# A change to a kernel

A Trainium2 kernel in raw Bass. Each change is traced through the code before it is run; then its result is given, and at the end why.

## The inputs

From the reference program:

~~~python
D_MODEL = 1024
BATCH = 1
SEQ = 1024
DEPTH = 2
DEC_BATCH = 1
DEC_SEQ = 32
PAST_LEN = 512
CHUNK = 64
N_A = DEPTH // 2
N_B = DEPTH - N_A
GLA_HEADS = 4
GLA_DK = D_MODEL // 2 // GLA_HEADS
GLA_DV = D_MODEL // GLA_HEADS
GLA_GATE_RANK = 16
GLA_TAU = 16.0
MLA_HEADS = 8
NOPE_DIM = 128
ROPE_DIM = 64
V_DIM = 128
Q_RANK = 512
KV_RANK = 256
ROPE_THETA = 10000.0
Q_BLOCK = 128
D_FF = 2816
CONV_W = 3
EPS = 1e-6
kernel_name = "yoco_gla_mla_convglu_stream_step"
_drawn_inputs = setup_inputs
def setup_inputs(seed: int = 0) -> dict:
    key = jax.random.key(seed)
    ks = iter(jax.random.split(key, 40))
    def nrm(shape, scale=1.0):
        return scale * jax.random.normal(next(ks), shape, jnp.float32)
    def gain(shape):
        return 1.0 + nrm(shape, 0.02)
    dk, dv = GLA_HEADS * GLA_DK, GLA_HEADS * GLA_DV
    return {
        "x_prompt": nrm((BATCH, SEQ, D_MODEL)),
        "x_sample": nrm((DEC_BATCH, DEC_SEQ, D_MODEL)),
        "state_gla": nrm((N_A, DEC_BATCH, GLA_HEADS, GLA_DK, GLA_DV)),
        "state_ffn_conv": nrm((DEPTH, DEC_BATCH, CONV_W - 1, D_FF)),
        "cache_mla_ckv": nrm((DEC_BATCH, PAST_LEN, KV_RANK)),
        "cache_mla_kpe": nrm((DEC_BATCH, PAST_LEN, ROPE_DIM)),
        "norm_mix": gain((DEPTH, D_MODEL)),
        "norm_ffn": gain((DEPTH, D_MODEL)),
        "w_ffn_in": nrm((DEPTH, D_MODEL, 2 * D_FF), D_MODEL ** -0.5),
        "ffn_conv_w": nrm((DEPTH, CONV_W, D_FF), CONV_W ** -0.5),
        "ffn_conv_b": nrm((DEPTH, D_FF), 0.02),
        "w_ffn_out": nrm((DEPTH, D_FF, D_MODEL), 0.5 * D_FF ** -0.5),
        "w_gla_in": nrm((N_A, D_MODEL, 2 * dk + 2 * dv), D_MODEL ** -0.5),
        "w_gla_a1": nrm((N_A, D_MODEL, GLA_GATE_RANK), D_MODEL ** -0.5),
        "w_gla_a2": nrm((N_A, GLA_GATE_RANK, dk), GLA_GATE_RANK ** -0.5),
        "b_gla_a": nrm((N_A, dk), 0.1),
        "gla_out_norm": gain((N_A, GLA_DV)),
        "w_gla_out": nrm((N_A, dv, D_MODEL), 0.5 * dv ** -0.5),
        "w_mla_dq": nrm((N_B, D_MODEL, Q_RANK), D_MODEL ** -0.5),
        "mla_q_norm": gain((N_B, Q_RANK)),
        "w_mla_uq": nrm((N_B, Q_RANK, MLA_HEADS * (NOPE_DIM + ROPE_DIM)), Q_RANK ** -0.5),
        "mla_qn_norm": gain((N_B, NOPE_DIM)),
        "mla_qp_norm": gain((N_B, ROPE_DIM)),
        "w_mla_out": nrm((N_B, MLA_HEADS * V_DIM, D_MODEL), 0.5 * (MLA_HEADS * V_DIM) ** -0.5),
        "kv_stream_norm": gain((D_MODEL,)),
        "w_mla_dkv": nrm((D_MODEL, KV_RANK + ROPE_DIM), D_MODEL ** -0.5),
        "mla_kv_norm": gain((KV_RANK,)),
        "w_mla_ukv": nrm((KV_RANK, MLA_HEADS * (NOPE_DIM + V_DIM)), KV_RANK ** -0.5),
        "mla_kn_norm": gain((NOPE_DIM,)),
        "mla_kp_norm": gain((ROPE_DIM,)),
    }
def setup_inputs(seed=0):
    import zlib
    import numpy as np
    out = dict(_drawn_inputs(seed))
    spreads = {}
    factors = {'cache_mla_kpe': 3.42,
     'ffn_conv_b': 6.778,
     'gla_out_norm': 8.0,
     'mla_q_norm': 8.0,
     'mla_qn_norm': 8.0,
     'mla_qp_norm': 30.233,
     'kv_stream_norm': 2.774,
     'mla_kv_norm': 3.056,
     'mla_kn_norm': 8.0,
     'mla_kp_norm': 9.134}
    for name, (base, spread) in spreads.items():
        noise = np.random.default_rng([zlib.crc32(name.encode()), seed]).standard_normal(out[name].shape)
        drawn = base * np.exp(spread * noise) if base else spread * noise
        out[name] = __import__('jax').numpy.asarray(drawn.astype(out[name].dtype))
    for name, factor in factors.items():
        out[name] = (out[name] * factor).astype(out[name].dtype)
    return out
~~~

## The kernel

This version passes the check below. Parts that the changes do not touch are left out, as marked.

~~~python
from contextlib import ExitStack
import numpy as np
import concourse.bass as bass
from concourse import mybir
F32 = mybir.dt.float32
F32R = mybir.dt.float32r
U32 = mybir.dt.uint32
ALU = mybir.AluOpType
ACT = mybir.ActivationFunctionType
AX = mybir.AxisListType
P = 128
D = 1024
KD = D // P
SEQ, DEC, PAST = 1024, 32, 512
T = SEQ + DEC
TC = T // 3
NCH = T // TC
EPS = 1e-6
GH, DK, DV, GRANK = 4, 128, 256, 16
GRP = 128
NG = SEQ // GRP
LEVELS = (64, 32, 16, 8, 4, 2, 1)
TAU = 16.0
MH, NOPE, ROPE, QR, KVR = 8, 128, 64, 512, 256
NKEY = SEQ + PAST + DEC
KC = NKEY // 4
KT = 13
MP = MH // 2
SCALE = float(NOPE + ROPE) ** -0.5
# ... lines 30 to 35 left out
CW = GW - 2
WC = 2048
TOK = [(t * P, P) for t in range(NG)] + [(SEQ, DEC)]
R_MIX, R_FFN, R_KVS, R_GON, R_BA, R_QN, R_KVN, R_KN, R_QNN, R_QP, R_KP = \
# ... lines 40 to 42 left out
def constants():
# ... lines 44 to 46 left out
    for m in range(P):
        half, first, r = ROPE // 2, m // ROPE * ROPE, m % ROPE
# ... lines 49 to 61 left out
def build(nc, A, O):
    ctx = ExitStack()
    with ctx:
        base = (nc.sbuf_base + 31) // 32 * 32
        def at(name, shape, col, dt=F32):
            return nc.alloc_sbuf_tensor_at(name, shape, dt, offset=base + 4 * col)
        xT = at("xT", [P, KD, T], 0)
        H = KD * T
# ... lines 70 to 72 left out
        W = H + 2 * KD * T
# ... lines 74 to 77 left out
        SM = R + 18272
# ... lines 79 to 83 left out
        epsc = at("epsc", [P, 1], SM + 7 * P + 448)
# ... lines 85 to 133 left out
        M4 = R + 6 * NKEY + 2 * T
        cqr = at("cqr", [P, 4, T], M4)
        X4 = M4 + 4 * T
        cst = at("cst", [P, 4, KVR], X4)
        kq = at("kq", [P, T], X4)
        kpe = nr
        CP = KVR + ROPE
        ost = [at("ost0", [P, 3, CP], X4), at("ost1", [P, 3, CP], W + 1024), at("ost2", [P, 3, CP], W + 5120)]
        cqh = at("cqh", [P, 4, T], H, F32R)
# ... lines 143 to 156 stand in the diff
        kvl = [at(f"kvl{i}", [P, KVW], KVL_AT[i], F32R) for i in range(2)]
        kvraw = [at(f"kvraw{i}", [P, KVW], KVL_AT[i]) for i in range(2)]
        uqh = [at(f"uqh{i}", [P, UQW], UQ_AT[i], F32R) for i in range(2)]
        uql = [at(f"uql{i}", [P, UQW], UQL_AT[i], F32R) for i in range(2)]
        uqraw = [at(f"uqraw{i}", [P, UQW], UQL_AT[i]) for i in range(2)]
        K_AT, KL_AT = (W + 2048 - NKEY, H), (W + 4096, H + NKEY)
        Q_AT = (R + 2 * NKEY + KT * P, H + 2 * NKEY)
        V_AT = (R + 2 * NKEY, H + 2 * NKEY + 2 * T)
        P_AT = (R + 2 * NKEY + KT * P + 2 * T, H + 2 * NKEY + 2 * T + KT * P)
# ... lines 166 to 187 left out
        ps = ctx.enter_context(nc.psum_tensor("ps", [P, 8, 512], F32))
        flat = ps[:, :, :].rearrange("p b n -> p (b n)")
        sems = {}
        def S(name):
            if name not in sems:
                sems[name] = ctx.enter_context(nc.semaphore(name))
            return sems[name]
# ... lines 195 to 200 left out
        def act_split(act, c, cols, bufs=None):
# ... lines 202 to 204 left out
            act.activation(hi[:, 0:cols], raw[:, 0:cols], ACT.Copy).then_inc(S("w_hi"), 1)
        def pool_split(pool, c, cols, bufs=None):
            slot, n, loads, _ = c
            hi, raw, lo = bufs or (whi[slot], wraw[slot], wlo[slot])
            pool.wait_ge(S("w_hi"), n + 1)
            pool.tensor_tensor(lo[:, 0:cols], raw[:, 0:cols],
                               hi[:, 0:cols].bitcast(F32), ALU.subtract).then_inc(S("w_lo"), 1)
        def sp_load(sp, c, parts):
            for dst, src in parts:
                sp.dma_start(dst, src).then_inc(S(f"w_loaded{c[0]}"), 16)
# ... lines 215 to 227 left out
        A_BANKS, B_BANKS, C_BANKS = (0, 1, 2), (3, 4, 5), (6, 7)
        def tc(j):
            return slice(j * TC, (j + 1) * TC)
        PIECES = [(0, 0, TC, 0), (1, 0, TC, TC), (2, 0, SEQ - 2 * TC, 2 * TC), (2, SEQ - 2 * TC, DEC, SEQ + 2)]
        POOL_LO = 4
        RING = 6
        def ring_row(q, k):
            return (7 * q + k) % RING
        def norm_square_act(act, n, j, k, blocks):
            q = NCH * (n - 1) + j
            act.wait_ge(S("down_added"), 2 + 24 * (blocks - 1) + KD * j + k + 1)
            row = RING + 2 + q % 2
            if k < 7:
                row, before = ring_row(q, k), 7 * q + k - RING
                if before >= 0:
                    act.wait_ge(S("sq_added"), 6 * (before // 7) + max(before % 7, 1))
            elif j == 2:
                act.wait_ge(S("sum_mm"), NCH * n + 1)
            act.activation(sq_of[n][:, row, :], xT[:, k, tc(j)], ACT.Square).then_inc(S("sq"), 1)
        def norm_add_pool(pool, n, j, k):
            q, buf = NCH * (n - 1) + j, sq_of[n]
            total = buf[:, RING + q % 2, :]
            pool.wait_ge(S("sq"), 8 * q + k + 1)
# ... lines 251 to 256 left out
        def norm_act(act, n, m, blocks, split=None):
            def sq(j, ks):
# ... lines 259 to 277 left out
        def norm_root_act(act, n, j):
            act.wait_ge(S("sum_mm"), NCH * n + j + 1)
            act.activation(nr[:, tc(j)], ps[:, j, 0:TC], ACT.Ln, bias=epsc[:, 0:1],
                           scale=1.0 / D).then_inc(S("norm_ln"), 1)
            act.wait_ge(S("norm_ln"), NCH * n + j + 1)
            act.activation(nr[:, tc(j)], nr[:, tc(j)], ACT.Exp, scale=-0.5).then_inc(S("norm_root"), 1)
        def x_root_act(act, j):
# ... lines 285 to 288 left out
            act.activation(ps[:, j, 0:TC], ps[:, j, 0:TC], ACT.Exp, scale=-0.5).then_inc(S("norm_root"), 1)
        def norm_sum_pe(pe, n, j):
            q = NCH * (n - 1) + j
            pe.wait_ge(S("sq_added"), 6 * q + 6)
            pe.wait_ge(S("sq"), 8 * q + 8)
# ... lines 294 to 297 left out
        def norm_h_dve(dve, n, row, j, k):
# ... lines 299 to 304 left out
            dve.scalar_tensor_tensor(h32[:, k, tc(j)], xT[:, k, tc(j)], par[:, 0, row + k:row + k + 1],
# ... lines 306 to 311 left out
        def norm_out_dve(dve, n, m, row, chunks=range(NCH)):
            for j in chunks:
# ... lines 314 to 321 stand in the diff
                    norm_h_dve(dve, n, row, 0, i - 15)
                if i >= 21:
                    norm_lo_dve(dve, m, 0, [i - 21 + POOL_LO])
                if after is not None:
                    after(dve, i)
            norm_lo_dve(dve, m, 0, [KD - 1])
            norm_out_dve(dve, n, m, row, [1, 2])
        def norm_hi_act(act, m, j, k):
            act.wait_ge(S("h32"), KD * (NCH * m + j) + k + 1)
            act.activation(hh[:, k, tc(j)], h32[:, k, tc(j)], ACT.Copy).then_inc(S("h_hi"), 1)
# ... lines 332 to 366 left out
        def down_pe(pe, c, before, a_hi, a_lo, bufs=None, ready=None, banks=C_BANKS,
                    after=None, by_chunk=True):
# ... lines 369 to 372 left out
            for i in range(KD * NCH):
# ... lines 374 to 376 left out
                if len(banks) == 2 or i >= 2:
                    pe.wait_ge(S("down_added"), before + i + 3 - len(banks))
# ... lines 379 to 385 left out
        def down_add(dve, before, i, j, m, banks):
            dve.wait_ge(S("down_mm"), before + i + 1)
            dve.tensor_tensor(xT[:, m, tc(j)], xT[:, m, tc(j)], ps[:, banks[i % len(banks)], 0:TC], ALU.add)\
               .then_inc(S("down_added"), 1)
        def down_dve(dve, before, banks=C_BANKS, by_chunk=True):
# ... lines 391 to 393 left out
        def sums_after(pe, n):
            def after(i):
# ... lines 396 to 440 left out
        def pe_ffn_start(pe, c, F, n, m, b0):
            wv = w_views(c[0], 0, KD, 2 * P)
            pe.wait_ge(S("w_lo"), c[1] + 1)
            for j in range(NCH):
                for part, banks in enumerate((A_BANKS, B_BANKS)):
                    if part == 1 and j == 0:
                        pe.wait_ge(S("down_added"), 2 + 24 * b0)
# ... lines 448 to 471 left out
        def pe_down_ffn(pe, c, before, grp_tiles, par_, after=None, by_chunk=True):
# ... lines 473 to 475 left out
        def pe_ffn(pe, layer, c0, b0, n, m):
# ... lines 477 to 491 left out
            pe_down_ffn(pe, chunk(c0 + 3 * NFG - 1), 24 * (b0 + NFG - 1), F0 + NF, 0,
                        after=(lambda i: y_pe(pe, i - 14) if 14 <= i < 23 else None) if layer
                        else sums_after(pe, 2), by_chunk=layer == 0)
        def act_ffn_e(act, layer, nxt, F, f, q, par_, gpar):
# ... lines 496 to 508 left out
            act.activation(fahi[:, gpar, par_, :], fa32[:, gpar, par_, :], ACT.Copy).then_inc(S("a_hi"), 1)
# ... lines 510 to 526 left out
        def dve_ffn_e(dve, layer, F, f, par_, gpar):
            cv = par[:, 1 + layer, :]
            src, dst = fg[:, par_, :], fc[:, par_, 0:CW]
# ... lines 530 to 603 left out
        def z_bank_free(who, j, h):
# ... lines 605 to 607 left out
            elif u >= 2:
                before = u - 2 if j < 2 else u - 4
# ... lines 610 to 629 left out
        def pe_gla_head(pe, h, banks, after=None):
# ... lines 631 to 662 left out
            for g in range(NG):
                cols = slice(g * GRP, (g + 1) * GRP)
# ... lines 665 to 737 left out
        STATE_BANKS = (3, 4)
# ... lines 739 to 761 left out
        def act_gla_qk(act, n, i, j):
            act.wait_ge(S("qk_mm"), n)
            act.activation(gq[:, i, tc(j)], ps[:, (A_BANKS, B_BANKS)[i][j], 0:TC], ACT.Copy,
                           scale=DK ** -0.5 if i == 0 else 1.0).then_inc(S("qk_sb"), 1)
# ... lines 766 to 772 left out
        def act_gla_start(act):
# ... lines 774 to 780 left out
            def z_abs(j, h):
# ... lines 782 to 784 left out
                act.activation(zab[h][:, tc(j)], ps[:, Z_BANKS[j][h], 0:TC], ACT.Abs,
                               bias=par[:, 0, R_BA + h:R_BA + h + 1]).then_inc(S("z_abs"), 1)
# ... lines 787 to 821 left out
        def act_gla_head(act, h):
# ... lines 823 to 870 left out
            for j in range(NCH):
                act.wait_ge(S("o_sum_mm"), h * NCH + j + 1)
                act.activation(gq[:, 0, tc(j)], ps[:, B_BANKS[j], 0:TC], ACT.Ln, bias=epsc[:, 0:1],
                               scale=1.0 / DV).then_inc(S("o_ln"), 1)
                act.wait_ge(S("o_ln"), h * NCH + j + 1)
                act.activation(gq[:, 0, tc(j)], gq[:, 0, tc(j)], ACT.Exp, scale=-0.5).then_inc(S("o_root"), 1)
            def ga_hi(j):
                act.wait_ge(S("ga32"), h * NCH + j + 1)
                act.activation(gahi[:, :, tc(j)], go[:, :, tc(j)], ACT.Copy).then_inc(S("ga_hi"), 1)
# ... lines 880 to 904 left out
        def dve_gla_head(dve, h, final):
# ... lines 906 to 973 left out
            for g in range(NG + 1):
                dve.wait_ge(S("state_mm"), h * 9 + g + 1)
                src = ps[:, STATE_BANKS[g % 2], 0:DV]
                if g == 0:
                    dve.tensor_copy(gS[:, 0, :], src).then_inc(S("state"), 1)
# ... lines 979 to 1063 left out
        def pool_gla_head(pool, h):
            slot, n, _, _ = gc(h, 2)
            pool.wait_ge(S("w_hi"), n + 1)
            for q in range(4):
                cols = slice(q * WC // 4, (q + 1) * WC // 4)
# ... lines 1069 to 1108 left out
        MLA_N = (KVR, P, 2 * P, 2 * P)
        MLA_ROW = (R_KVS, R_KVS, R_MIX + KD, R_MIX + KD)
        def scale_dve(dve, i):
# ... lines 1112 to 1114 left out
            for k in range(KD):
                v = wraw[slot][:, k * n:(k + 1) * n]
                row = MLA_ROW[i] + k
# ... lines 1118 to 1122 left out
        def split_scaled_act(act, i):
            slot, cols = (C_MLA + i) % 2, KD * MLA_N[i]
            act.wait_ge(S("mla_scaled"), i + 1)
            act.activation(whi[slot][:, 0:cols], wraw[slot][:, 0:cols], ACT.Copy).then_inc(S("w_hi"), 1)
        def prep_units(p):
            parts = {"k0": 4, "k1": 4, "ks0": 4, "ks1": 4, "q0": 3, "q1": 3, "qs0": 3, "qs1": 3, "p": 3, "ps": 3, "r": 3}
# ... lines 1129 to 1135 stand in the diff
                    units += [(p, "v", 0, j) for j in (range(4) if name == "va" else range(4, 7))]
                else:
                    kind, hp = name.rstrip("01"), int(name[-1]) if name[-1] in "01" else 0
                    units += [(p, kind, hp, j) for j in range(parts[name])]
            return units
        def prep_all():
            out, late = [], []
            for p in range(MP):
# ... lines 1144 to 1148 left out
        PREP = prep_all()
# ... lines 1150 to 1179 left out
        def split_kv_act(act, p):
            act.wait_ge(S(f"kv_loaded{p % 2}"), 64 * (p // 2 + 1))
            act.activation(kvh[p % 2][:, :], kvraw[p % 2][:, :], ACT.Copy).then_inc(S("up_hi"), 1)
        def split_uq_act(act, p):
            act.wait_ge(S(f"uq_loaded{p % 2}"), 64 * (p // 2 + 1))
            act.activation(uqh[p % 2][:, :], uqraw[p % 2][:, :], ACT.Copy).then_inc(S("up_hi"), 1)
# ... lines 1186 to 1192 left out
                .then_inc(S("up_lo"), 1)
        def unit_cols(kind, j):
            size = KC if kind[0] == "k" else TC
# ... lines 1196 to 1203 stand in the diff
                n = 2 * p + hp
                return normed((n - 1) // 2, "k", (n - 1) % 2) if n else 0
            n = Q_USERS.index((p, kind, hp))
            return normed(*Q_USERS[n - 1]) if n else 0
        NORMS = [u[:3] for u in PREP if u[1] in ("ks", "qs", "ps") and u[3] == LAST[u[1]]]
        def normed(p, kind, hp):
            return NORMS.index((p, kind[0] + "s", hp)) + 1
        def pe_unit(pe, i):
            p, kind, hp, j = PREP[i]
# ... lines 1213 to 1247 left out
            elif kind == "r":
                if j == 0:
                    pe.wait_ge(S("normed"), normed(p, "p", 0))
                last = pe.matmul(ps[:, bank, 0:TC], rot[:, :], pw[:, tc(j)], start=True, stop=True)
            else:
                wait_taken(pe, (p, kind[0], hp, j))
                cols = unit_cols(kind, j)
# ... lines 1255 to 1257 left out
        def act_unit(act, i):
            p, kind, hp, j = PREP[i]
            if ON_DVE[i]:
                return
            bank, cols = unit_bank(i), unit_cols(kind, j)
            src = ps[:, bank, 0:cols.stop - cols.start]
            act.wait_ge(S("unit_mm"), i + 1)
            if kind in "kqp":
                if j == 0:
                    if buffer_before(p, kind, hp):
                        act.wait_ge(S("normed"), buffer_before(p, kind, hp))
# ... lines 1269 to 1278 stand in the diff
            act.activation(sq_buf(kind)[:, cols], src, ACT.Ln, bias=epsc[:, 0:1], scale=1.0 / rows)\
               .then_inc(S("unit_act"), 1)
            if j == LAST[kind]:
                wait_taken(act, PREP[i])
                width = NKEY if kind == "ks" else T
                act.activation(sq_buf(kind)[:, 0:width], sq_buf(kind)[:, 0:width], ACT.Exp, scale=-0.5)\
                   .then_inc(S("root"), 1)
        def dve_unit(dve, i):
            p, kind, hp, j = PREP[i]
            bank = unit_bank(i)
            if kind == "v":
# ... lines 1290 to 1292 left out
                src = ps[:, bank, :].rearrange("p (t h v) -> p h t v", t=2, h=2)
# ... lines 1294 to 1298 left out
            elif kind == "r":
                v = pw[:, tc(j)]
# ... lines 1301 to 1304 left out
                dve.tensor_tensor(v, v, cos[:, 0, tc(j)], ALU.mult).then_inc(S("rope_cos"), 1)
                wait_taken(dve, PREP[i])
                dve.wait_ge(S("rope_cos"), p * NCH + j + 1)
# ... lines 1308 to 1314 stand in the diff
                                         ALU.mult, ALU.mult).then_inc(S("normed"), 1)
        def load_k(sp, h):
            sp.dma_start(akraw[h % 2][:, :], A["s_k"][h]).then_inc(S(f"head_loaded{h % 2}"), 16)
        def load_q(sp, h):
            sp.dma_start(aqraw[h % 2][:, :], A["s_q"][h]).then_inc(S(f"head_loaded{h % 2}"), 16)
# ... lines 1320 to 1333 left out
        def sp_prep(sp, p):
# ... lines 1335 to 1341 left out
            if p + 1 < MP:
                weights(p + 1)
            def k_out(hp):
                sp.wait_ge(S("normed"), normed(p, "k", hp))
# ... lines 1346 to 1352 stand in the diff
            def v_out():
                wait_taken(sp, (p, "v", 0, 6))
                for hp in range(2):
                    sp.dma_start(A["s_v"][2 * p + hp][:, 0:(KT - 1) * P], vst[:, hp, 0:KT - 1, :].rearrange("p t v -> p (t v)"))\
                      .then_inc(S("v_left"), 16)
                    sp.dma_start(A["s_v"][2 * p + hp][0:DEC, (KT - 1) * P:KT * P], vst[0:DEC, hp, KT - 1, :])\
# ... lines 1359 to 1365 left out
            else:
                v_out()
                if p == MP - 1:
                    wait_unit(sp, (p, "k", 1, 3))
                    sp.wait_ge(S("k_left0"), 16)
                    sp.wait_ge(S("q_left"), 16)
# ... lines 1372 to 1380 left out
            if p == MP - 1:
# ... lines 1382 to 1386 left out
                sp.wait_ge(S("k_left0"), 16 * MP)
                load_p(sp, 1)
            q_out(1)
        ATT = [(t * P, P, 0, P * (t + 1)) for t in range(NG)] + [(SEQ, DEC, SEQ, PAST + DEC)]
        UP = [0, 1, 2, 8, 3, 4, 5, 6, 7]
        STEPS = [(h, t) for h in range(MH) for t in (UP if h % 2 else UP[::-1])]
        NS = len(STEPS)
        def key_tiles(t):
            q0, m, k0, nk = ATT[t]
            return [(k0 + i * P, min(P, nk - i * P)) for i in range((nk + P - 1) // P)]
        ROUNDS = [-(-len(key_tiles(t)) // 4) for _, t in STEPS]
        ROUND_END = [sum(ROUNDS[:s + 1]) for s in range(NS)]
        def round_tiles(s, r_):
            n = len(key_tiles(STEPS[s][1]))
            per = -(-n // ROUNDS[s])
            return range(per * r_, min(n, per * r_ + per))
# ... lines 1403 to 1414 stand in the diff
            return [w[p % 2][:, :].rearrange("p (k n) -> p k n", k=2) for w in (moh, mol)]
        def pe_pair_tile(pe, p, i, bank):
            m, j = tile_of(i, True)
            o = p % 2
            for k in range(2):
                last = mm3(ps[:, bank, 0:TC], [v[:, k, m * P:(m + 1) * P] for v in mo_view(p)],
                           (oh[o][:, k, tc(j)], ol[o][:, k, tc(j)]), k == 0, k == 1)
# ... lines 1422 to 1427 stand in the diff
        SPLITS += [("mo", MP - 1)]
        def wait_split(who, part, kind, n):
            who.wait_ge(S(f"att_{part}"), SPLITS.index((kind, n)) + 1)
        def pe_att(pe):
            def free(*banks):
                for u in range(len(PREP) - 8, len(PREP)):
                    if unit_bank(u) in banks:
                        pe.wait_ge(S(TAKEN[u][0]), TAKEN[u][1])
            def score(s):
# ... lines 1437 to 1440 left out
                q0, m, k0, nk = ATT[t]
                if s % 9 == 0:
                    wait_split(pe, "lo", "q", h)
                    wait_split(pe, "lo", "p", h)
# ... lines 1445 to 1454 left out
            def turn(s):
                t = STEPS[s][1]
                q0, m, k0, nk = ATT[t]
# ... lines 1458 to 1473 left out
            def weigh(s):
                h, t = STEPS[s]
                q0, m, k0, nk = ATT[t]
# ... lines 1477 to 1479 left out
                if s >= 1:
                    pe.wait_ge(S("o_lo"), s)
                tiles = key_tiles(t)
                for i, (kk0, n) in enumerate(tiles):
                    last = pe.matmul(ps[:, 6, 0:m], av[h % 2][0:n, kk0 // P, :], aPT[s % 2][0:n, i, 0:m],
                                     start=(i == 0), stop=(i == len(tiles) - 1))
# ... lines 1486 to 1519 stand in the diff
            act.activation(akh[h % 2][:, :], akraw[h % 2][:, :], ACT.Copy).then_inc(S("att_hi"), 1)
        def q_split(act, h):
            act.wait_ge(S(f"head_loaded{h % 2}"), 64 * (h // 2 + 1))
            act.activation(aqh[h % 2][:, :], aqraw[h % 2][:, :], ACT.Copy).then_inc(S("att_hi"), 1)
        def p_split(act, h):
            act.wait_ge(S(f"head_loaded{h % 2}"), 64 * (h // 2 + 1))
            act.activation(aph[h % 2][:, :], apraw[h % 2][:, :], ACT.Copy).then_inc(S("att_hi"), 1)
        def act_att(act):
            act.wait_ge(S("rope_sum"), NCH * MP)
            act.wait_ge(S("k_left0"), 16 * MP)
            act.wait_ge(S("k_left1"), 16 * MP)
            for s in range(NS + 2):
                if 1 <= s <= NS:
                    t = STEPS[s - 1][1]
                    m = ATT[t][1]
                    for r_ in range(ROUNDS[s - 1]):
# ... lines 1536 to 1540 left out
                        buf, bank = aPT[(s - 1) % 2], 4 + g % 2
# ... lines 1542 to 1544 left out
                        src = ps[:, bank, 0:nt * P].rearrange("p (k q) -> p k q", q=P)
                        act.activation(buf[:, i0:i0 + nt, 0:m], src[:, :, 0:m], ACT.Copy).then_inc(S("probsT"), 1)
                if s < NS:
                    h, t = STEPS[s]
                    q0, m, k0, nk = ATT[t]
# ... lines 1550 to 1552 left out
                    act.activation(aP[s % 2][0:m, 0:nk], flat[0:m, 1024 * (s % 2):1024 * (s % 2) + nk], ACT.Exp,
                                   bias=nb[0:m, s % 2:s % 2 + 1], scale=SCALE,
                                   accum_out=ls[0:m, s % 2:s % 2 + 1]).then_inc(S("exp"), 1)
                if s >= 2:
                    h, t = STEPS[s - 2]
                    q0, m, k0, nk = ATT[t]
                    p = h // 2
                    act.wait_ge(S("att_mm"), s - 1)
                    if (s - 2) % 18 == 0 and p >= 2:
                        act.wait_ge(S("down_mm"), fill_before(p - 1))
                    act.activation(oh[p % 2][:, h % 2, q0:q0 + m], ps[:, 6, 0:m], ACT.Copy).then_inc(S("o_hi"), 1)
                if s < NS:
                    h, t = STEPS[s]
                    if h + 1 < MH:
                        if s % 9 == 3:
                            head_split(act, h + 1)
                        if s % 9 == 4:
# ... lines 1570 to 1576 stand in the diff
                            act.wait_ge(S("down_mm"), fill_before(p - 1))
                        act.activation(moh[p % 2][:, :], moraw[p % 2][:, :], ACT.Copy).then_inc(S("att_hi"), 1)
# ... lines 1579 to 1585 stand in the diff
                if s < NS:
                    h, t = STEPS[s]
                    q0, m, k0, nk = ATT[t]
# ... lines 1589 to 1592 left out
                        dve.memset(flat[0:64, c0 + nk - 64:c0 + nk], MASKED).then_inc(S("masked"), 1)
                        dve.wait_ge(S("masked"), sum(t_ < NG for _, t_ in STEPS[:s + 1]))
                    dve.tensor_reduce(mx[0:m, two], flat[0:m, c0:c0 + nk], AX.X, ALU.max).then_inc(S("max"), 1)
# ... lines 1596 to 1601 stand in the diff
                    dve.wait_ge(S("rl"), s + 1)
                    dve.tensor_scalar(aP[s % 2][0:m, 0:nk], aP[s % 2][0:m, 0:nk], rl[0:m, two],
                                      None, ALU.mult).then_inc(S("probs"), 1)
                if s >= 2:
                    h, t = STEPS[s - 2]
                    q0, m, k0, nk = ATT[t]
                    o = h // 2 % 2
                    dve.wait_ge(S("o_hi"), s - 1)
# ... lines 1610 to 1616 stand in the diff
                                "mo": (mol, moraw, moh)}[kind]
                wait_split(pool, "hi", kind, n)
                pool.tensor_tensor(out[n % 2][:, :], raw[n % 2][:, :], hi[n % 2][:, :].bitcast(F32), ALU.subtract)\
                    .then_inc(S("att_lo"), 1)
        def sp_att(sp):
            sp.wait_ge(S("rope_sum"), NCH * MP)
            load_mo(sp, 0)
# ... lines 1624 to 1629 stand in the diff
                load_v(sp, h)
                if h % 2 == 0:
                    sp.wait_ge(S("down_mm"), fill_before(h // 2 - 1))
                    load_mo(sp, h // 2)
            sp.wait_ge(S("scores"), 9 * (MH - 1))
# ... lines 1635 to 1637 left out
        def pe_mla(pe):
            pe.wait_ge(S("w_lo"), C_MLA + 1)
            wv = w_views(C_MLA % 2, 0, KD, KVR)
            for j in range(NCH):
                for i in range(2):
# ... lines 1643 to 1647 left out
                    if j == NCH - 1:
                        last.then_inc(S("ckv_mm"), 1)
# ... lines 1650 to 1663 left out
            last.then_inc(S("ckv_mm"), 1)
            pe.wait_ge(S("cache_loaded"), 16 * 5)
            pe.wait_ge(S("down_added"), 2 + 24 * B_MLA)
# ... lines 1667 to 1693 left out
            def out_turn(t):
# ... lines 1695 to 1703 left out
                pe.transpose(ps[0:n, bank, KVR:CP], kpe[0:ROPE, t0:t0 + n], ident[0:ROPE, 0:ROPE]).then_inc(S("out_mm"), 1)
            for i in range(4):
# ... lines 1706 to 1708 left out
                if i == 0:
                    pe.wait_ge(S("ckv_root"), 1)
# ... lines 1711 to 1746 left out
        def act_mla(act):
            split_scaled_act(act, 1)
            for i in range(2):
                act.wait_ge(S("ckv_mm"), i + 1)
                for j in range(NCH):
                    bank = (A_BANKS, B_BANKS)[i][j]
                    act.activation(cqr[:, 2 + i, tc(j)], ps[:, bank, 0:TC], ACT.Copy)
                    last = act.activation(cqr[:, i, tc(j)], ps[:, bank, 0:TC], ACT.Square)
                last.then_inc(S("ckv_sb"), 1)
            split_scaled_act(act, 2)
            act.wait_ge(S("kpe_mm"), 1)
            act.wait_ge(S("h32"), KD * NCH * 3)
# ... lines 1759 to 1764 stand in the diff
                   .then_inc(S("latent_hi"), 1)
            act.wait_ge(S("cache_mm"), 3)
            act.activation(kph[:, SEQ:SEQ + PAST], ps[:, A_BANKS[0], 0:PAST], ACT.Copy)
            act.activation(khl[0:ROPE, SEQ:SEQ + PAST], ps[0:ROPE, A_BANKS[0], 0:PAST], ACT.Copy)\
# ... lines 1769 to 1779 stand in the diff
            for j in range(NCH):
                last = act.activation(kq[:, tc(j)], ps[:, A_BANKS[j], 0:TC], ACT.Ln,
                                      bias=epsc[:, 0:1], scale=1.0 / ROPE)
            last.then_inc(S("kpe_root"), 1)
            act.wait_ge(S("kpe_root"), 1)
            act.activation(kq[:, :], kq[:, :], ACT.Exp, scale=-0.5).then_inc(S("kpe_root"), 1)
# ... lines 1786 to 1804 left out
            act.activation(khl[0:ROPE, SEQ + PAST:NKEY], kpe[0:ROPE, SEQ:T], ACT.Copy).then_inc(S("latent_hi"), 1)
# ... lines 1806 to 1813 left out
            for i in (0, 2):
                act.wait_ge(S("cq_sb"), i + 1)
                act.activation(cqs[:, i, :], cqr[:, i, :], ACT.Square).then_inc(S("cq_sq"), 1)
# ... lines 1817 to 1820 left out
            for j in range(NCH):
                act.activation(cqs[:, 0, tc(j)], ps[:, B_BANKS[j], 0:TC], ACT.Ln, bias=epsc[:, 0:1],
                               scale=1.0 / QR).then_inc(S("cq_ln"), 1)
            for j in range(NCH):
                act.wait_ge(S("cq_ln"), j + 1)
                last = act.activation(cqs[:, 0, tc(j)], cqs[:, 0, tc(j)], ACT.Exp, scale=-0.5)
            last.then_inc(S("cq_ln"), 1)
            act.wait_ge(S("outs_left"), 128)
            for u in range(4, len(PREP)):
                act_unit(act, u)
# ... lines 1831 to 1837 stand in the diff
                    split_kv_act(act, p + 1)
                if p + 1 < MP and (kind, hp, j) == (second, 0, 2):
                    split_uq_act(act, p + 1)
                if PREP[u] == (MP - 1, "qs", 0, 2):
# ... lines 1842 to 1845 left out
        def dve_mla(dve):
            for i in (1, 2):
                scale_dve(dve, i)
            for r_ in range(3):
                dve.wait_ge(S("latent_hi"), r_ + 1)
                cached = slice(SEQ, SEQ + PAST)
                src, hi, lo = (ps[:, C_BANKS[r_], 0:PAST], chi[:, r_, cached], clo[:, r_, cached]) if r_ < 2 else \
                    (ps[ROPE:P, A_BANKS[0], 0:PAST], kph[ROPE:P, cached], khl[ROPE:P, cached])
                dve.tensor_tensor(lo, src, hi.bitcast(F32), ALU.subtract).then_inc(S("latent_lo"), 1)
            scale_dve(dve, 3)
            dve.wait_ge(S("ckv_root"), 2)
# ... lines 1857 to 1879 left out
            for i in (1, 3):
                dve.wait_ge(S("cq_sb"), i + 1)
                dve.tensor_tensor(cqs[:, i, :], cqr[:, i, :], cqr[:, i, :], ALU.mult).then_inc(S("cq_sq_dve"), 1)
            dve.wait_ge(S("cq_ln"), 4)
            for i in range(4):
                dve.scalar_tensor_tensor(cqr[:, i, :], cqr[:, i, :], par[:, 0, R_QN + i:R_QN + i + 1],
                                         cqs[:, 0, :], ALU.mult, ALU.mult).then_inc(S("cq_normed"), 1)
# ... lines 1887 to 1894 left out
        def pool_mla(pool):
# ... lines 1896 to 1907 left out
            for i in range(2):
                pool.wait_ge(S("cq_hi"), i + 1)
                pool.wait_ge(S("cq_normed"), 4)
# ... lines 1911 to 1916 left out
        def sp_mla(sp):
# ... lines 1918 to 1921 left out
            sp.wait_ge(S("down_added"), 2 + 24 * B_MLA)
# ... lines 1923 to 1930 left out
            for i in range(2):
                sp.wait_ge(S(("ckv_mm", "kpe_mm")[i]), (2, 1)[i])
# ... lines 1933 to 1942 left out
            sp.dma_start(O["ckv_sample"][0], ost[2][0:DEC, 2, 0:KVR]).then_inc(S("outs_left"), 16)
            sp.dma_start(O["kpe_sample"][0], ost[2][0:DEC, 2, KVR:CP]).then_inc(S("outs_left"), 16)
# ... lines 1945 to 1958 left out
        def y_pe(pe, u):
            t, half, _, _ = Y_UNITS[u]
            t0, n = TOK[t]
            pe.wait_ge(S("down_added"), 2 + 24 * (B_FFN1 + NFG - 1) + 12 * (half + 1))
# ... lines 1963 to 1974 left out
        def _(sp):
            def x_load(tiles):
                for t in tiles:
                    t0, n = TOK[t]
                    src = A["x_prompt"][0, t0:t0 + n, :] if t < NG else A["x_sample"][0]
                    sp.dma_start(xs[0:n, t, :], src).then_inc(S(f"x_loaded{t // 3}"), 16)
# ... lines 1981 to 1988 left out
            def row(tile, r, src):
                n, w = src.shape
                sp.dma_start(prow[r:r + n, tile, 0:w], src).then_inc(S("rows"), 16)
# ... lines 1992 to 2024 left out
            for t, half, name, count in Y_UNITS:
                t0, n = TOK[t]
                cols = slice(half * 512, (half + 1) * 512)
                sp.wait_ge(S(name), count)
                dst = O["y_prompt"][0, t0:t0 + n, cols] if t < NG else O["y_sample"][0, :, cols]
                sp.dma_start(dst, ys[0:n, t, cols]).then_inc(S("y_left"), 16)
# ... lines 2031 to 2045 left out
        def _(act):
# ... lines 2047 to 2070 left out
            act.activation(zah[:, :], za[:, :], ACT.Copy).then_inc(S("za_sb"), 1)
# ... lines 2072 to 2080 left out
            for u, place, src in y_copies("y_sb_a"):
                act.wait_ge(S("y_mm"), u + 1)
                act.activation(place, src, ACT.Copy).then_inc(S("y_sb_a"), 1)
# ... lines 2084 to 2162 left out
def kernel(**inputs):
# ... lines 2164 to 2166 left out
    arrays, A, O = {}, {}, {}
# ... lines 2168 to 2170 left out
    for name, a in arrays.items():
        A[name] = nc.dram_tensor(name, a.shape, mybir.dt.from_np(a.dtype), kind="ExternalInput").ap()
    for name, shape in OUTPUTS:
        O[name] = nc.dram_tensor("out_" + name, shape, F32, kind="ExternalOutput").ap()
    for name, shape in SCRATCH:
        A[name] = nc.dram_tensor(name, shape, F32, kind="Internal").ap()
# ... lines 2177 to 2179 left out
~~~

## The check

Each version is built for the chip and then run in the instruction-level simulator with its race detector on. The run must end, and the outputs must be finite and agree with the reference within bounds. A version can fail by a data race, a semaphore race, a deadlock, NaN or inf, wrong values, a read of memory that it has not written, or a refusal by the build. The simulator fills memory that was never written with NaN and refuses most reads of bytes that still belong to an earlier tile.

## Change 1, to the kernel above

~~~diff
--- before.py
+++ after.py
@@ -143,14 +143,15 @@
         cql = at("cql", [P, 4, T], H + 4 * T, F32R)
         cqs = at("cqs", [P, 4, T], H + 4 * T)
         HL = H + 8 * T
+        KVW, UQW = 2 * 512, 4 * 384
         kw = [at(f"kw{i}", [P, NKEY], HL + i * NKEY) for i in range(2)]
         ksq = at("ksq", [P, NKEY], HL + 2 * NKEY)
         vst = at("vst", [P, 2, KT, P], M4)
         qw = at("qw", [P, T], M4 + 2 * KT * P)
+        qw_last = at("qw_last", [P, T], W - UQW - T)
         qsq = at("qsq", [P, T], M4 + 2 * KT * P + T)
         pw = at("pw", [P, T], M4 + 2 * KT * P + 2 * T)
         arp = at("arp", [P, TC], W + 7680)
-        KVW, UQW = 2 * 512, 4 * 384
         KV_AT, KVL_AT = (W, W + 2560), (W + 4096, W + 6656)
         UQ_AT, UQL_AT = (W + 1024, W - 2 * UQW), (W + 5120, W - UQW)
         kvh = [at(f"kvh{i}", [P, KVW], KV_AT[i], F32R) for i in range(2)]
@@ -314,8 +315,8 @@
                 for k in range(KD):
                     norm_h_dve(dve, n, row, j, k)
                 norm_lo_dve(dve, m, j)
-        def down_norm_dve(dve, before, n, m, row, banks, after=None):
-            for i in range(KD * NCH):
+        def down_norm_dve(dve, before, n, m, row, banks, after=None, first=0):
+            for i in range(first, KD * NCH):
                 j, k = i // KD, i % KD
                 down_add(dve, before, i, j, k, banks)
                 if 0 <= i - 15 < KD:
@@ -1129,7 +1130,7 @@
             if p == 0:
                 order = ["k0", "ks0", "k1", "ks1", "q0", "va", "qs0", "vb", "p", "ps", "q1", "r", "qs1"]
             else:
-                order = ["k0", "va", "ks0", "p", "k1", "ps", "vb", "q0", "ks1", "qs0", "r", "q1", "qs1"]
+                order = ["k0", "va", "ks0", "p", "k1", "ps", "vb", "q0", "r", "ks1", "qs0", "q1", "qs1"]
             units = []
             for name in order:
                 if name[0] == "v":
@@ -1196,8 +1197,10 @@
             return slice(j * size, (j + 1) * size)
         def sq_buf(kind):
             return ksq if kind[0] == "k" else qsq
-        def unit_buf(kind, hp):
-            return kw[hp] if kind[0] == "k" else qw if kind[0] == "q" else pw
+        def unit_buf(p, kind, hp):
+            if kind[0] == "q":
+                return qw_last if (p, hp) == (MP - 1, 1) else qw
+            return kw[hp] if kind[0] == "k" else pw
         Q_USERS = [u[:3] for u in PREP if u[1] in "qp" and u[3] == 0]
         def buffer_before(p, kind, hp):
             if kind == "k":
@@ -1269,10 +1272,10 @@
                     if kind == "k" and p:
                         act.wait_ge(S(f"k_left{hp}"), 16 * p)
                     if kind == "q" and 2 * p + hp:
-                        act.wait_ge(S("q_left"), 16 * (2 * p + hp))
+                        act.wait_ge(S("q_left"), 16 * (2 * p + hp - ((p, hp) == (MP - 1, 1))))
                     if kind == "p" and p:
                         act.wait_ge(S("p_left"), 16 * p)
-                act.activation(unit_buf(kind, hp)[:, cols], src, ACT.Copy)
+                act.activation(unit_buf(p, kind, hp)[:, cols], src, ACT.Copy)
                 act.activation(sq_buf(kind)[:, cols], src, ACT.Square).then_inc(S("unit_act"), 1)
                 return
             rows = ROPE if kind == "ps" else P
@@ -1308,7 +1311,7 @@
                 dve.tensor_tensor(v, v, arp[:, :], ALU.add).then_inc(S("rope_sum"), 1)
             elif kind in ("ks", "qs", "ps") and j == LAST[kind]:
                 row = {"ks": R_KN, "qs": R_QNN, "ps": R_QP}[kind]
-                buf, sq = unit_buf(kind, hp), sq_buf(kind)
+                buf, sq = unit_buf(p, kind, hp), sq_buf(kind)
                 dve.wait_ge(S("root"), normed(p, kind, hp))
                 width = NKEY if kind == "ks" else T
                 dve.scalar_tensor_tensor(buf[:, 0:width], buf[:, 0:width], par[:, 0, row:row + 1], sq[:, 0:width],
@@ -1346,7 +1349,7 @@
                 sp.dma_start(A["s_k"][2 * p + hp], kw[hp][:, :]).then_inc(S(f"k_left{hp}"), 16)
             def q_out(hp):
                 sp.wait_ge(S("normed"), normed(p, "q", hp))
-                sp.dma_start(A["s_q"][2 * p + hp], qw[:, :]).then_inc(S("q_left"), 16)
+                sp.dma_start(A["s_q"][2 * p + hp], unit_buf(p, "q", hp)[:, :]).then_inc(S("q_left"), 16)
             def p_out():
                 sp.wait_ge(S("rope_sum"), NCH * (p + 1))
                 sp.dma_start(A["s_p"][p], pw[:, :]).then_inc(S("p_left"), 16)
@@ -1403,12 +1406,22 @@
         def round_at(s, r_):
             return ROUND_END[s] - ROUNDS[s] + r_
         FILL = [0, 0, 1, 1, 1, 2, 2, 2, 2, 2, 2, 2, 2, 2, 1, 1, 1, 0]
+        LAST_FILL = 5
         def fill_tiles(s):
-            if s < 18 or s >= NS:
+            if s == NS:
+                return range(0, 3)
+            if s == NS + 1:
+                return range(3, LAST_FILL)
+            if s < 18:
                 return range(0)
             at = s % 18
             first = sum(FILL[:at])
             return range(first, first + FILL[at])
+        def fill_part(s, place):
+            tiles = fill_tiles(s)
+            if s >= NS:
+                return tiles if place == 0 else range(0)
+            return tiles[place:place + 1]
         def fill_before(p):
             return 24 * (B_MLA + p)
         def mo_view(p):
@@ -1422,6 +1435,8 @@
             last.then_inc(S("down_mm"), 1)
         FILL_BANK = (7,)
         LAST_BANKS = (7, 4, 5, 6)
+        def last_bank(i):
+            return LAST_BANKS[(i - LAST_FILL) % len(LAST_BANKS)]
         SPLITS = []
         for h in range(MH):
             SPLITS += [("k", h), ("q", h), ("p", h)] + ([("mo", h // 2 - 1)] if h and h % 2 == 0 else [])
@@ -1486,34 +1501,33 @@
                 last.then_inc(S("att_mm"), 1)
             def fill(s, place):
                 p = s // 18 - 1
-                for i in fill_tiles(s)[place:place + 1]:
+                for i in fill_part(s, place):
                     if i == 0:
-                        pe.wait_ge(S("o_lo"), 18 * (p + 1))
+                        pe.wait_ge(S("o_lo"), 18 * (p + 1) if s < NS else NS - 9 + 3)
                         wait_split(pe, "lo", "mo", p)
                     pe.wait_ge(S("down_added"), 2 + fill_before(p) + i)
                     pe_pair_tile(pe, p, i, 7)
             for s in range(NS + 2):
                 if s < NS:
                     score(s)
+                if s >= NS:
+                    fill(s, 0)
                 if 1 <= s <= NS:
                     turn(s - 1)
-                fill(s, 0)
+                if s < NS:
+                    fill(s, 0)
                 if s >= 2:
                     weigh(s - 2)
                 fill(s, 1)
             before = fill_before(MP - 1)
             after = sums_after(pe, 3)
-            wait_split(pe, "lo", "mo", MP - 1)
-            for i in range(KD * NCH):
+            for i in range(LAST_FILL, KD * NCH):
                 if i % KD == 0:
                     pe.wait_ge(S("o_lo"), NS - 9 + (3, 7, 9)[i // KD])
-                if i == LAST_BANKS.index(6):
+                if last_bank(i) == 6:
                     pe.wait_ge(S("o_lo"), NS)
-                if i >= len(LAST_BANKS):
-                    pe.wait_ge(S("down_added"), 2 + before + i + 1 - len(LAST_BANKS))
-                else:
-                    pe.wait_ge(S("down_added"), 2 + before)
-                pe_pair_tile(pe, MP - 1, i, LAST_BANKS[i % len(LAST_BANKS)])
+                pe.wait_ge(S("down_added"), 2 + before + max(i + 1 - len(LAST_BANKS), LAST_FILL))
+                pe_pair_tile(pe, MP - 1, i, last_bank(i))
                 after(i)
         def head_split(act, h):
             act.wait_ge(S(f"head_loaded{h % 2}"), 64 * (h // 2 + 1))
@@ -1570,7 +1584,7 @@
                             q_split(act, h + 1)
                         if s % 9 == 5:
                             p_split(act, h + 1)
-                    if s % 9 == 7 and h % 2:
+                    if s % 9 == (1 if h == MH - 1 else 7) and h % 2:
                         p = h // 2
                         act.wait_ge(S("mo_loaded"), 32 * (p + 1))
                         if p >= 2:
@@ -1579,7 +1593,7 @@
         def dve_att(dve):
             def add(s, place):
                 p = s // 18 - 1
-                for i in fill_tiles(s)[place:place + 1]:
+                for i in fill_part(s, place):
                     m, j = tile_of(i, True)
                     down_add(dve, fill_before(p), i, j, m, FILL_BANK)
             for s in range(NS + 2):
@@ -1596,6 +1610,8 @@
                     dve.wait_ge(S("max"), s + 1)
                     dve.tensor_scalar(nb[0:m, two], mx[0:m, two], -SCALE, None, ALU.mult).then_inc(S("neg_max"), 1)
                 add(s, 0)
+                if s == 9:
+                    dve.wait_ge(S("q_left"), 16 * MH)
                 if s < NS:
                     dve.wait_ge(S("exp"), s + 1)
                     dve.reciprocal(rl[0:m, two], ls[0:m, two]).then_inc(S("rl"), 1)
@@ -1610,7 +1626,8 @@
                     dve.tensor_tensor(ol[o][:, h % 2, q0:q0 + m], ps[:, 6, 0:m],
                                       oh[o][:, h % 2, q0:q0 + m].bitcast(F32), ALU.subtract).then_inc(S("o_lo"), 1)
                 add(s, 1)
-            down_norm_dve(dve, fill_before(MP - 1), 3, 3, R_FFN + KD, LAST_BANKS)
+            down_norm_dve(dve, fill_before(MP - 1), 3, 3, R_FFN + KD,
+                          [last_bank(i) for i in range(KD * NCH)], first=LAST_FILL)
         def pool_att(pool):
             for kind, n in SPLITS:
                 out, raw, hi = {"k": (akl, akraw, akh), "q": (aql, aqraw, aqh), "p": (apl, apraw, aph),
@@ -1624,6 +1641,7 @@
             for h in range(2, MH):
                 sp.wait_ge(S("scores"), 9 * (h - 1))
                 load_k(sp, h)
+                sp.wait_ge(S("q_left"), 16 * MH)
                 load_q(sp, h)
                 load_p(sp, h)
                 sp.wait_ge(S("att_mm"), 9 * (h - 1))
@@ -1759,6 +1777,11 @@
             for j in range(NCH):
                 last = act.activation(kpe[:, tc(j)], ps[:, A_BANKS[j], 0:TC], ACT.Copy)
             last.then_inc(S("kpe_sb"), 1)
+            act.wait_ge(S("ckv_mm"), 3)
+            for j in range(NCH):
+                last = act.activation(cqr[:, 0, tc(j)], ps[:, B_BANKS[j], 0:TC], ACT.Ln, bias=epsc[:, 0:1],
+                                      scale=1.0 / KVR)
+            last.then_inc(S("ckv_root"), 1)
             for r_ in range(2):
                 act.wait_ge(S("cache_mm"), r_ + 1)
                 act.activation(chi[:, r_, SEQ:SEQ + PAST], ps[:, C_BANKS[r_], 0:PAST], ACT.Copy)\
@@ -1769,11 +1792,6 @@
                .then_inc(S("latent_hi"), 1)
             act.wait_ge(S("kpe_sb"), 1)
             act.activation(kq[:, :], kpe[:, :], ACT.Square).then_inc(S("kpe_sb"), 1)
-            act.wait_ge(S("ckv_mm"), 3)
-            for j in range(NCH):
-                last = act.activation(cqr[:, 0, tc(j)], ps[:, B_BANKS[j], 0:TC], ACT.Ln, bias=epsc[:, 0:1],
-                                      scale=1.0 / KVR)
-            last.then_inc(S("ckv_root"), 1)
             act.wait_ge(S("ckv_root"), 1)
             act.activation(cqr[:, 0, :], cqr[:, 0, :], ACT.Exp, scale=-0.5).then_inc(S("ckv_root"), 1)
             act.wait_ge(S("kpe_mm"), 2)
@@ -1831,7 +1849,7 @@
                 p, kind, hp, j = PREP[u]
                 if PREP[u] in CQ_AFTER:
                     for i in ((0, 1), (2, 3))[CQ_AFTER.index(PREP[u])]:
-                        act.wait_ge(S("cq_normed"), 4)
+                        act.wait_ge(S("cq_normed"), i + 1)
                         act.activation(cqh[:, i, :], cqr[:, i, :], ACT.Copy).then_inc(S("cq_hi"), 1)
                 first, second = ("qs", "ps") if p == 0 else ("ps", "qs")
                 if p + 1 < MP and (kind, hp, j) == (first, 0, 2):
~~~

### Trace

**Step 1. Hunks in order.**
- `KVW, UQW` moves up. New SBUF buffer `qw_last`, `[P, T]`, at column `W - UQW - T`.
- `down_norm_dve` gains `first`.
- `PREP` for p > 0: `r` moves ahead of `ks1` and `qs0`.
- `unit_buf` takes p. Unit q of (3, 1) uses `qw_last`.
- The `q_left` wait of that unit drops from 112 to 96.
- `act_unit`, `dve_unit` and `q_out` take the new buffer.
- `fill_tiles` adds tiles 0 to 4 of the last pair at s = 72 and 73. `fill_part` and `last_bank` are new.
- The PE loop puts those fills before `turn`; the tail starts at 5.
- The ACT split of `mo` 3 moves from s = 70 to s = 64.
- DVE adds through `fill_part`, waits for `q_left` 128 at s = 9, and its tail starts at 5.
- SP waits for `q_left` 128 before `load_q(h)`, h ≥ 2.
- The ACT `Ln` for `ckv_root` moves ahead of the cache copies.
- The `cq_normed` wait goes from 4 to i + 1.

**Step 2. Where `qw_last` lies.** T = 1056 and UQW = 1536, so it covers W-2592 to W-1536. `UQL_AT` gives `uql[0]`/`uqraw[0]` W-3072 to W-1536 and `uql[1]` W-1536 to W. The new buffer is inside slot 0 and ends exactly where slot 1 begins. W = H + 16896, so it starts at H+14304. `ksq` ends at H + 8448 + 3·1568 = H+13152, which is clear of it. Slot 0 serves pairs 0 and 2; pair 3 uses slot 1. Is a pair-2 matmul still reading `uql[0]` when ACT writes? ACT first waits for `unit_mm` i+1 of the (3, 1) unit. The Trainium skill on TensorE says that matmuls complete in program order, so every pair-2 read has ended. `if p + 1 < MP` stops any later load into the slot.

**Step 3. First reader of `qw_last`.** ACT copies three chunks (0:352, 352:704, 704:1056) and fills all 1056 columns. DVE multiplies in place after `root`, and `q_out(1)` sends `unit_buf(p, "q", 1)` after `normed`. Every user follows the same name. The scratch `qsq` is still guarded by `buffer_before`, which waits for `normed` of the previous q user.

**Step 4. `q_left`.** Unit (3, 0) already waits for 96, so the new wait for (3, 1) adds nothing, and it needs nothing for `qw`. Transfers (3, 0) and (3, 1) may now be in flight together. Could a wait be met by a mixture of the two? The DMA notes warn of this for partial counts. The printed waits are 16, values up to 96, and 128. The value 128 is the total, while 96 was reached before (3, 0) was issued. No printed wait asks for 112.

**Step 5. Reuse of `qw_last` bytes in attention.** Printed head buffers in H end with P slot 1, from H + 6912. If it holds two T rows it ends at H+9024, below H+14304. The places of `oh`, `ol`, `aP`, `aPT` and `mo*` are left out. The new DVE wait at s = 9 precedes `probs` of step 9. ACT's `oh` write for head 1 needs `att_mm` 10, which needs those probabilities, so head-1 rows of `oh` and `ol` are ordered after the DMA. Head-0 rows would not be. Whether they overlap cannot be read from the printed lines. SP waits for 128 before `load_q(2)`, so s_q[7] has landed before it is read back.

**Step 6. Reordered `PREP`.** `r` needs `normed(p, "p")`, produced at `ps`, which still stands earlier. `rope_cos` and `rope_sum` count p·3+j, and the relative order of `r` units is unchanged. `NORMS`, `Q_USERS` and `unit_bank` are indexed through `PREP`. `arp` occupies W+7680 to W+8032, beyond `kvraw[1]`, which ends at W+7680. ACT's next `pw` write still waits for `p_left`. SP reaches `sp_att` only after `q_out(1)`, so an earlier `rope_sum` does not let it run ahead. The interleaving in `prep_all` is left out.

**Step 7. Fills at the end.** FILL sums to 3 + 18 + 3 = 24. NS = 72; 72//18-1 = 3 and 73//18-1 = 3. PE at s = 72 takes tiles 0, 1, 2 in bank 7. Tile 0 waits for `o_lo` 72-9+3 = 66. Head 7 runs `UP`: steps 63, 64, 65 are token tiles 0, 1, 2, covering columns 0 to 383; chunk 0 is 0 to 351. The inputs are present.
DVE at s = 72 adds tiles 0, 1, 2 before its wait for `o_hi` 71. Does anything circle? Its s = 71 work needs weigh(69), which PE did at s = 71. PE tile 1 waits for DVE's add of tile 0, and DVE is already there. At s = 73 PE tile 3 needs tiles 0 to 2 added, done at DVE s = 72. DVE's remaining s = 72 work needs weigh(70), issued in PE's s = 72. PE's weigh(71) needs `o_lo` 71 from DVE s = 72. The chain moves forward.

**Step 8. Tail banks.** `last_bank`: 5→7, 6→4, 7→5, 8→6, 9→7, 23→5. Tiles 5 to 8 wait for five adds; tile 9 waits for six, so tile 5 has left bank 7; tile 23 waits for 20, so tile 19 has left bank 5. At i = 8 `o_lo` 72 frees bank 6. Banks 4 and 5 last carry transposes; weigh(71) consumes their ACT copies, though its wait is in left-out lines. Chunk 1 needs `o_lo` 70 and chunk 2 needs 72, and both are waited for. DVE's list has 24 entries, so `banks[i % 24]` is `last_bank(i)`. The first norm action is at i = 15, so starting at 5 drops none. `sums_after` is left out; sums cannot be due before i = 5, since chunk 0 has eight adds.

**Step 9. `mo` 3 at s = 64.** `SPLITS` ends k7, q7, p7, mo3. ACT issues the head-7 splits at s = 57, 58, 59, then mo3 at 64: same order. The load needs `down_mm` at `fill_before(2)`, whose last tile PE issues by s = 52, and ACT repeats that wait before overwriting slot 1. Pool follows `att_hi`, and PE tile 0 waits for the lo part.

**Step 10. `ckv_root`.** The `ckv_mm` 3 increment stands before PE's `cache_loaded` wait, so it precedes `cache_mm`. Its squares were signalled by `ckv_sb`. The kpe square moved behind it feeds `kpe_mm` 2, and that sum uses A banks after the cache work. `Exp` keeps its wait for `ckv_root` 1. No cycle appears.

**Step 11. `cq_normed`.** DVE normalizes i = 0..3 in place, incrementing each time. ACT reads `cqr[:, i]` at i + 1 and writes `cqh`, H to H+4T, while DVE still reads `cqs[:, 0]` at H+4T: adjacent, disjoint. Pool, whose `cql` aliases `cqs`, keeps its wait for 4.

**Step 12. Weighing.** No printed line shows a fault. The riskiest access is the DMA out of `qw_last` against later tenants of W-2592 to W-1536, closed for head 1 by `dve.wait_ge(S("q_left"), 16 * MH)` at s = 9. A data race with an unseen head-0 or `mo` buffer is the remaining risk. The forecast is a pass.

Verdict before the run: it passes the check (chance of passing: 77 in 100).

### Result

The version failed with a data race.

~~~text
RaceCondition: Single-core race (core 0)
WRITE(qw_last_130) without proper synchronization with prior op READ(uqh1_141) which is PE instruction #9626, but this WRITE is only synchronized with PE instructions through #9609.
Prior Instruction I-14137 :  PE Matmult out=[dt.float32@ps_set+1024:[[4096, 128], [1, 352]]] in=[dt.float32r@cql_123_set+1760:[[4224, 128], [1, 352]], dt.float32r@uqh1_141_set+512:[[1536, 128], [1, 128]]] start_tensor_calc=False stop_tensor_calc=False tile_size=(128, 128) tile_position=(0, 0) 
Current Instruction I-2975 : ACT Activation wait:S[q_left]>=96 out=[dt.float32@qw_last_130_set:[[1056, 128], [1, 352]]] in=[dt.float32@ps_set:[[4096, 128], [1, 352]], 0, 1, 0] func=ActivationFunctionType.Copy 
~~~

## Trying a fix

The ACT write of columns 0:352 of `qw_last` is synchronized with PE only through #9609, while PE #9626 reads `uqh1`. The assignment `UQ_AT, UQL_AT = (W + 1024, W - 2 * UQW), (W + 5120, W - UQW)` gives hi slots W+1024 and W-3072, and lo slots W+5120 and W-1536. Step 2 paired them by slot. The new `at("qw_last", ...)` line, W-2592 to W-1536, therefore lies inside `uqh1`, which chunks 1 and 2 of unit (3, 1) still need. The buffer must lie in dead space. W+2048 to W+3104 holds only the tail of `uqh0` and part of `kvh1`, both finished, and misses both `K_AT[0]` and `KL_AT[0]`. Unprinted attention buffers likely reuse it, so ACT and SP must wait for the last q store before attention.

~~~diff
--- before.py
+++ after.py
@@ -149,5 +149,5 @@
         vst = at("vst", [P, 2, KT, P], M4)
         qw = at("qw", [P, T], M4 + 2 * KT * P)
-        qw_last = at("qw_last", [P, T], W - UQW - T)
+        qw_last = at("qw_last", [P, T], W + 2048)
         qsq = at("qsq", [P, T], M4 + 2 * KT * P + T)
         pw = at("pw", [P, T], M4 + 2 * KT * P + 2 * T)
@@ -1541,4 +1541,5 @@
         def act_att(act):
             act.wait_ge(S("rope_sum"), NCH * MP)
+            act.wait_ge(S("q_left"), 16 * MH)
             act.wait_ge(S("k_left0"), 16 * MP)
             act.wait_ge(S("k_left1"), 16 * MP)
@@ -1638,4 +1639,5 @@
         def sp_att(sp):
             sp.wait_ge(S("rope_sum"), NCH * MP)
+            sp.wait_ge(S("q_left"), 16 * MH)
             load_mo(sp, 0)
             for h in range(2, MH):
~~~

The new range no longer touches `uqh1` or `uql1`. The existing `unit_mm` wait orders the write after the pair-2 reads of `uqh0` and the pair-3 reads of `kvh1`. `q_out(1)` precedes `sp_att`, so the two waits for 128 should close no cycle, and they order the writes of `act_att` and `load_mo` after the store. Remaining risks are an unprinted buffer used late in the projections and another fault hidden in the fills or reordered units. Chance of passing: 72 in 100.

The patched version passed the check.

The run confirms that moving `qw_last` off `uqh1` cures the fault; the patched version was not run on a chip. Step 2 read each tuple as one slot's high and low places, and so gave both ranges below W to `uql`. That the range "holds only" two buffers is true of the printed ones. That pair 3's readers of `kvh1` all come before unit (3, 1) rests partly on the interleaving in `prep_all`, which is left out. The two added waits rest on a guess at left-out buffers, and no run tested them alone. They give up overlap of the last q store with the start of attention, and make the `q_left` waits at s = 9 and before `load_q(h)` redundant.

## Why change 1 failed

Of PE's reads, a wait for one chunk's matmul frees only those of that matmul and earlier ones. ACT's copy of chunk 0 waits for that chunk's `unit_mm` and for `q_left` 96; nothing makes it wait for chunks 1 and 2. The rule comes from PE's program order. Before the change `qw` lay in the M4 area, away from the weights.

A chip can be harmed too: the engines run independently, so q values can replace weights that later chunks multiply with, giving a wrong head 7 (not run).

The trace in hindsight. Step 2 went wrong. It wrote "`UQL_AT` gives `uql[0]`/`uqraw[0]` W-3072 to W-1536 and `uql[1]` W-1536 to W". It took the two ranges below W for one array's two slots, and therefore looked only for pair-2 readers.

Evaluating `UQ_AT[i]` for i = 1 would have shown pair 3's high weights under the buffer. The chunk loop then shows that those weights are still in use. Step 3 followed writers and readers of `qw_last` by name only.

Step 12 repeated the error by ranking only later tenants as a risk. Its "No printed line shows a fault" is false: the printed `UQ_AT` line puts `uqh1` under the buffer. The fill tiles of step 7 and the tail banks of step 8 hold on recount.

To carry over. When a buffer is placed by hand inside a region of slot tables, index each table for every slot and name the array under each column. If that array feeds the same unit's later chunks, a wait for the first chunk's matmul does not free it.
